# A change to a kernel

A Trainium2 kernel in Tile. Each change is traced through the code before it is run; then its result is given, and at the end why.

## The inputs

From the reference program:

~~~python
D_MODEL = 1024
BATCH = 1
SEQ = 2048
DEPTH = 1
MIX_WIDTH = D_MODEL
MLSTM_HEADS = 4
MLSTM_WIDTH = MIX_WIDTH // 2
MLSTM_V_DIM = MLSTM_WIDTH // MLSTM_HEADS
MLSTM_QK_DIM = MLSTM_V_DIM // 2
QK_WIDTH = MLSTM_HEADS * MLSTM_QK_DIM
QK_CONV = 4
CHUNK = 64
POOL_WIDTH = MIX_WIDTH - MLSTM_WIDTH
POOL_WINDOWS = (2, 4, 8, 16)
POOL_GROUPS = len(POOL_WINDOWS)
POOL_GROUP_DIM = POOL_WIDTH // POOL_GROUPS
D_FF = 2816
FFN_CONV = 3
EPS = 1e-6
SPLITS = (2 * QK_WIDTH,
          2 * QK_WIDTH + MLSTM_WIDTH,
          2 * QK_WIDTH + 2 * MLSTM_WIDTH,
          2 * QK_WIDTH + 2 * MLSTM_WIDTH + 2 * MLSTM_HEADS)
IN_WIDTH = SPLITS[-1] + POOL_WIDTH
kernel_name = "hymba_mlstm_multiscale_pool_convffn"
_drawn_inputs = setup_inputs
def setup_inputs(seed: int = 0) -> dict:
    key = jax.random.key(seed)
    ks = jax.random.split(key, 16)
    f32 = jnp.float32
    nrm = lambda k, shape, s: (jax.random.normal(k, shape, f32) * s).astype(f32)
    f_bias = jnp.broadcast_to(jnp.linspace(3.0, 6.0, MLSTM_HEADS, dtype=f32), (DEPTH, MLSTM_HEADS))
    b_gates = jnp.concatenate([nrm(ks[3], (DEPTH, MLSTM_HEADS), 0.1),
                               f_bias + nrm(ks[4], (DEPTH, MLSTM_HEADS), 0.1)], axis=-1)
    return {
        "x": nrm(ks[0], (BATCH, SEQ, D_MODEL), 1.0),
        "mix_norm": 1.0 + nrm(ks[1], (DEPTH, D_MODEL), 0.02),
        "w_in": nrm(ks[2], (DEPTH, D_MODEL, IN_WIDTH), D_MODEL ** -0.5),
        "b_gates": b_gates,
        "w_qk_conv": nrm(ks[5], (DEPTH, QK_CONV, 2 * QK_WIDTH), QK_CONV ** -0.5),
        "head_norm": 1.0 + nrm(ks[6], (DEPTH, MLSTM_WIDTH), 0.02),
        "w_pool": nrm(ks[7], (DEPTH, POOL_GROUPS, POOL_GROUP_DIM, POOL_GROUP_DIM), POOL_GROUP_DIM ** -0.5),
        "pool_scale": 1.0 + nrm(ks[8], (DEPTH, POOL_WIDTH), 0.02),
        "w_out": nrm(ks[9], (DEPTH, MIX_WIDTH, D_MODEL), MIX_WIDTH ** -0.5),
        "ffn_norm": 1.0 + nrm(ks[10], (DEPTH, D_MODEL), 0.02),
        "w_up": nrm(ks[11], (DEPTH, D_MODEL, 2 * D_FF), D_MODEL ** -0.5),
        "w_ffn_conv": nrm(ks[12], (DEPTH, FFN_CONV, 2 * D_FF), FFN_CONV ** -0.5),
        "b_ffn_conv": nrm(ks[13], (DEPTH, 2 * D_FF), 0.02),
        "w_down": nrm(ks[14], (DEPTH, D_FF, D_MODEL), D_FF ** -0.5),
        "final_norm": 1.0 + nrm(ks[15], (D_MODEL,), 0.02),
    }
def setup_inputs(seed=0):
    import zlib
    import numpy as np
    out = dict(_drawn_inputs(seed))
    spreads = {}
    factors = {'mix_norm': 3.136,
     'head_norm': 8.0,
     'pool_scale': 5.467,
     'ffn_norm': 4.608,
     'b_ffn_conv': 4.582,
     'final_norm': 2.864}
    for name, (base, spread) in spreads.items():
        noise = np.random.default_rng([zlib.crc32(name.encode()), seed]).standard_normal(out[name].shape)
        drawn = base * np.exp(spread * noise) if base else spread * noise
        out[name] = __import__('jax').numpy.asarray(drawn.astype(out[name].dtype))
    for name, factor in factors.items():
        out[name] = (out[name] * factor).astype(out[name].dtype)
    return out
~~~

## The kernel

This version passes the check below. Parts that the changes do not touch are left out, as marked.

~~~python
from contextlib import ExitStack
import concourse.bass as bass
import concourse.tile as tile
from concourse import mybir
F32 = mybir.dt.float32
F32R = mybir.dt.float32r
BF16 = mybir.dt.bfloat16
AF = mybir.ActivationFunctionType
ALU = mybir.AluOpType
AX = mybir.AxisListType
P = 128
SEQ = 2048
D = 1024
KT = D // P
BT = 512
NB = SEQ // BT
TT = BT // P
H = 4
DK = 64
DV = 128
VA = DV + 2
DFF = 2816
NJ = DFF // P
HT = 1024
HTT = HT // P
WINDOWS = (2, 4, 8, 16)
HALO = 16
EPS = 1e-6
V_MIX = 0
V_FFN = V_MIX + KT
V_HEAD = V_FFN + KT
V_PSC = V_HEAD + 4
V_QKC = V_PSC + 4
V_FC = V_QKC + 16
V_FB = V_FC + 2 * NJ * 3
V_BG = V_FB + 2 * NJ
V_N = V_BG + TT * 8
C_ID = 0
C_TRI = C_ID + P
C_TAB = C_TRI + P
C_N = C_TAB + 4 * HALO
GW = 32
NTMP = 6
NEG = -3.0e38
class Sides:
    def __init__(self):
        self.streams = []
    def add(self, steps, every=1):
        s = [steps, every, 0]
        self.streams.append(s)
        return s
    def tick(self):
        for s in list(self.streams):
            s[2] += 1
            if s[2] >= s[1]:
                s[2] = 0
                if next(s[0], self) is self:
                    self.streams.remove(s)
    def finish(self, *which):
        while any(s in self.streams for s in which or list(self.streams)):
            for s in which or list(self.streams):
                if s in self.streams and next(s[0], self) is self:
                    self.streams.remove(s)
def trunk(tc, x, xT, w_in, w_gate, w_pool, w_out, w_up, w_down, vecs, fin, cst, out):
    nc = tc.nc
    pe, act, dve, pool, sp = nc.tensor, nc.scalar, nc.vector, nc.gpsimd, nc.sync
    def f(ap):
        return ap.bitcast(F32)
    def split_h(h, src, scale=None):
        if scale is None:
            act.copy(out=h, in_=src)
        else:
            act.activation(h, src, AF.Copy, scale=scale)
    def split_l(h, l, src, scale=None):
        if scale is None:
            dve.tensor_tensor(out=l, in0=src, in1=f(h), op=ALU.subtract)
        else:
            dve.scalar_tensor_tensor(out=l, in0=src, scalar=scale, in1=f(h), op0=ALU.mult, op1=ALU.subtract)
    def split(h, l, src, scale=None):
        split_h(h, src, scale)
        split_l(h, l, src, scale)
    def products(o, terms, first=True, last=True):
        n = len(terms)
        for i, ((lh, ll), (rh, rl)) in enumerate(terms):
            pe.matmul(o, lhsT=lh, rhs=rh, start=first and i == 0, stop=False)
            pe.matmul(o, lhsT=lh, rhs=rl, start=False, stop=False)
            pe.matmul(o, lhsT=ll, rhs=rh, start=False, stop=last and i == n - 1)
    def paired_products(outs, terms, first=True):
        for n, (a, b) in enumerate(((0, 0), (0, 1), (1, 0))):
            for o, (l, r) in zip(outs, terms):
                pe.matmul(o, lhsT=l[a], rhs=r[b], start=first and n == 0, stop=n == 2)
    def parts(t, *idx):
        return t[(slice(None), 0) + idx], t[(slice(None), 1) + idx]
    sides = Sides()
    tick = sides.tick
    with ExitStack() as ctx:
        con = ctx.enter_context(tc.tile_pool(name="con", bufs=1, side="left"))
        psum = ctx.enter_context(tc.tile_pool(name="ps", bufs=2, space=bass.MemoryType.PSUM))
        dram = ctx.enter_context(tc.tile_pool(name="scr", bufs=1, space=bass.MemoryType.DRAM))
        sml = ctx.enter_context(tc.tile_pool(name="sml", bufs=2, side="left"))
        ctx.enter_context(tc.manual_schedule())
        def big():
            return psum.tile([P, 512], F32, tag="big", name="big", bufs=4)
        def bank(shape):
            return psum.tile(shape, F32, tag="mm", name="mm", bufs=2)
        def nbank(shape):
            return psum.tile(shape, F32, tag="num", name="num", bufs=2)
        def exp_ln_tables():
            act.preload_act_table_set("natural_log_exp_and_others")
        def wait(n):
            for _ in range(n):
                yield
        def rsqrt(ssq, n, scale, tables=False):
            v = sml.tile([P, n], F32, tag=f"rv{n}", name="rv")
            t = sml.tile([P, n], F32, tag=f"rt{n}", name="rt")
            y = sml.tile([P, n], F32, tag=f"ry{n}", name="ry")
            dve.tensor_scalar(v, ssq, scale, EPS, op0=ALU.mult, op1=ALU.add)
            if tables:
                exp_ln_tables()
            act.activation(t, v, AF.Ln)
            act.activation(y, t, AF.Exp, scale=-0.5)
            yield
            dve.tensor_tensor(out=t, in0=y, in1=y, op=ALU.mult)
            dve.tensor_tensor(out=t, in0=t, in1=v, op=ALU.mult)
            dve.tensor_scalar(t, t, -0.5, 1.5, op0=ALU.mult, op1=ALU.add)
            dve.tensor_tensor(out=y, in0=y, in1=t, op=ALU.mult)
            return y
        vec = con.tile([P, V_N], F32, name="vec")
        ident = con.tile([P, P], F32, name="ident")
        ones = con.tile([P, 1], F32, name="ones")
        ssq2 = con.tile([P, SEQ // P, 2], F32, name="ssq2")
        x2d = [dram.tile([P, D], F32, name=f"x2d{t}") for t in range(SEQ // P)]
        mix = tc.alloc_tile_pool(name="mix", bufs=1, side="left", reuse_waits="tile")
        sm1 = tc.alloc_tile_pool(name="sm1", bufs=2, side="right", reuse_waits="tile")
        ph1 = tc.alloc_tile_pool(name="ph1", bufs=1, side="right", reuse_waits="tile")
        hT = [ph1.tile([P, 2, BT], F32R, name=f"hT{k}") for k in range(KT)]
        mixT = [mix.tile([P, 2, BT], F32R, name=f"mixT{k}") for k in range(KT)]
# ... lines 138 to 144 left out
        def w_load(n):
            if n < len(units):
                raws[n] = mix.tile([P, 2, 512], F32, tag="wraw", name="wraw", bufs=2)
                sp.dma_start(raws[n], units[n])
        def w_split_h(n):
            if n < len(units):
                whl[n] = mix.tile([P, 2, 2, 512], F32R, tag="whl", name="whl", bufs=4)
                split_h(whl[n][:, 0], raws[n])
        def w_split_l(n):
            if n < len(units):
                split_l(whl[n][:, 0], whl[n][:, 1], raws.pop(n))
        used = [0]
        def project(op, evacuate, before=None):
            banks = [None] * 4
            for half in range(2):
# ... lines 160 to 180 left out
        flags = set()
        def until(*flag):
            while flag not in flags:
                yield
        def need(*flag):
            while flag not in flags:
                tick()
        free = {"mm": 2, "num": 2, "prs": 2, "tmp": NTMP, "kws": 1, "qss": 2}
        def take(ring, n=1):
            while free[ring] < n:
                yield
            free[ring] -= n
        def take_now(ring, n=1):
            while free[ring] < n:
                tick()
            free[ring] -= n
        def give(ring, n=1, lag=0):
            def later():
                yield from wait(lag)
                free[ring] += n
            if lag:
                sides.add(later())
            else:
                free[ring] += n
        def tmp():
            return ph1.tile([P, HALO + BT], F32, tag="tmp", name="tmp", bufs=NTMP)
        norm_r, norm_R = {}, {}
        def norm_scale(b):
            sq = sm1.tile([P, TT, 2], F32, tag="nsq", name="nsq")
            for t in range(TT):
                for i in range(2):
# ... lines 212 to 214 left out
                    if b or i:
                        yield from wait(2 if b else 1)
                    junk = ph1.tile([P, 512], BF16, tag="junk", name="junk")
                    act.activation(junk, xt[:, 0:512], AF.Square, accum_out=sq[:, t, i:i + 1])
                    give("tmp")
            ssq = sm1.tile([P, TT], F32, tag="nssq", name="nssq")
            dve.tensor_tensor(out=ssq, in0=sq[:, :, 0], in1=sq[:, :, 1], op=ALU.add)
            r = yield from rsqrt(ssq, TT, 1.0 / D)
            norm_r[b] = sm1.tile([P, TT], F32, tag="nr", name="nr")
            rs = sm1.tile([P, 2, TT], F32, tag="rs", name="rs")
            rh = sm1.tile([P, TT], F32R, tag="rh", name="rh")
# ... lines 226 to 231 left out
            dg = ph1.tile([P, 2, TT, P], F32R, tag="prs", name="prs", bufs=2)
            for i in range(2):
                dve.tensor_tensor(out=dg[:, i], in0=ident.unsqueeze(1).to_broadcast([P, TT, P]), in1=rs[:, i].unsqueeze(2).to_broadcast([P, TT, P]), op=ALU.mult)
            yield from wait(3)
            yield from take("mm")
            rp = bank([P, BT])
# ... lines 238 to 241 left out
            norm_R[b] = ph1.tile([P, BT], F32, tag="R", name="R", bufs=2)
# ... lines 243 to 245 left out
        def x_load(b, k):
            if b < NB and k < KT:
                xts[b, k] = ph1.tile([P, BT], F32, tag="xT", name="xT", bufs=2)
                sp.dma_start(xts[b, k], xT[b, k])
        def x_split(b, ks):
            for k in ks:
                g = vec[:, V_MIX + k:V_MIX + k + 1]
                xk = xts.pop((b, k))
                split_h(hT[k][:, 0], xk, g)
                yield
                split_l(hT[k][:, 0], hT[k][:, 1], xk, g)
                flags.add(("x", b, k))
                x_load(b, k + 2)
                yield
# ... lines 260 to 267 left out
        ones_r = ph1.tile([P, P], F32R, name="ones_r")
# ... lines 269 to 280 left out
        for _ in range(4):
            next(first)
        sides.add(first)
        tri = ph1.tile([P, P], F32R, name="tri")
        tab = ph1.tile([P, 4, HALO], F32, name="tab")
        cr = tmp()
        wgr = tmp()[:, 0:KT * 8].rearrange("p (k c) -> p k c", k=KT)
        wg = ph1.tile([P, KT, GW], F32R, name="wg")
        wpr = tmp()[:, 0:512]
        free["tmp"] -= 3
        wp = ph1.tile([P, 2, 512], F32R, name="wp")
        qk_halo = ph1.tile([P, 4, 3], F32, name="qk_halo")
        u = [ph1.tile([P, HALO + BT], F32, name=f"u{g}") for g in range(4)]
        C = ph1.tile([P, 2, VA], F32, name="C")
        c_now = ph1.tile([P, 2, 2, VA], F32R, tag="chl", name="chl", bufs=3)
        va = [ph1.tile([P, 2, H, VA], F32R, name=f"va{t}") for t in range(TT)]
        m_now = sm1.tile([1, TT + 1, H], F32, tag="mrow", name="mrow")
# ... lines 298 to 320 left out
        def in_op(b, channels):
            def op(w, kp, j, i):
                assert ("x", b, 2 * kp + j) in flags
                a, c = parts(hT[2 * kp + j]), parts(w, j)
                sl = slice(i * P, (i + 1) * P)
                if channels:
                    return (c[0][:, sl], c[1][:, sl]), a
                return (a[0][:, sl], a[1][:, sl]), c
            return op
        state = {}
        def gates(b):
            take_now("mm")
            gp = bank([GW, BT])
            for k in range(KT):
                for i in range(2):
                    pe.matmul(gp, lhsT=wg[:, k], rhs=hT[k][:, i], start=k == 0 and i == 0, stop=k == KT - 1 and i == 1)
            gl = ph1.tile([16, BT], F32, tag="gl", name="gl")
            act.copy(out=gl, in_=gp[0:16])
            give("mm")
            state["gl", b] = gl
            tick()
# ... lines 342 to 359 left out
        def in_phase(b):
            def qk_out(i, o):
# ... lines 362 to 364 left out
                if i == 0:
                    state["qk", b] = ph1.tile([P, 4, BT], F32, tag="qk", name="qk")
# ... lines 367 to 374 left out
            def v_out(t, o):
                if b:
                    need("hs", b - 1)
                split(va[t][:, 0, :, 0:DV], va[t][:, 1, :, 0:DV], o.rearrange("p (h c) -> p h c", h=H), norm_r[b][:, t:t + 1])
                flags.add(("v", b, t))
            def o_out(t, o):
                if b:
                    need("ho", b - 1)
                s = ph1.tile([P, 512], F32, tag=f"so{t}", name=f"so{t}")
                act.activation(s, o, AF.Copy, scale=norm_r[b][:, t:t + 1])
                state["so", b, t] = s
                if t == TT - 1:
                    for s in range(TT):
                        act.activation(state["so", b, s], state["so", b, s], AF.Sigmoid)
                    exp_ln_tables()
                    flags.add(("o", b))
            def u_out(g, o):
                if b:
                    need("pool", b - 1)
                dve.tensor_copy(u[g][:, 0:HALO], u[g][:, BT:BT + HALO])
                dve.tensor_tensor(out=u[g][:, HALO:], in0=o, in1=norm_R[b], op=ALU.mult)
# ... lines 396 to 407 left out
            def before(i):
                if i == 0 and b + 1 < NB:
                    sides.add(x_split(b + 1, range(KT)))
            project(in_op(b, True), u_out, before)
            flags.add(("u", b))
        def chain(b):
            nonlocal m_now
            gl = state.pop(("gl", b))
            yield from wait(3)
            yield from take("mm")
            gp = bank([P, TT, 16])
# ... lines 419 to 421 left out
            gt = sm1.tile([P, TT, 8], F32, tag="gt", name="gt")
# ... lines 423 to 427 left out
            lf = sm1.tile([P, TT, H], F32, tag="lf", name="lf")
            lfs = sm1.tile([P, 2, TT, H], F32R, tag="lfs", name="lfs")
            yield from until("qk", b)
            e = sm1.tile([P, TT, H], F32, tag="lfe", name="lfe")
            act.activation(e, gt[:, :, 4:8], AF.Abs)
            act.activation(e, e, AF.Exp, scale=-1.0)
            act.activation(e, e, AF.Ln, bias=ones)
            yield from wait(2)
            dve.scalar_tensor_tensor(out=lf, in0=gt[:, :, 4:8], scalar=0.0, in1=e, op0=ALU.min, op1=ALU.subtract)
            split_h(lfs[:, 0], lf)
            yield
            split_l(lfs[:, 0], lfs[:, 1], lf)
            yield from wait(3)
            yield from take("mm")
            bp = bank([P, TT * H])
# ... lines 443 to 445 left out
            bs = sm1.tile([P, TT * H], F32, tag="bs", name="bs")
            w = sm1.tile([P, TT * H], F32, tag="w", name="w")
            dve.tensor_copy(bs, bp)
            dve.tensor_tensor(out=w.rearrange("p (t h) -> p t h", t=TT), in0=gt[:, :, 0:4], in1=bs.rearrange("p (t h) -> p t h", t=TT), op=ALU.subtract)
            give("mm")
            yield from wait(2)
            yield from take("mm", 2)
            wt = bank([16, P])
# ... lines 454 to 457 left out
            ml = sm1.tile([16, P], F32, tag="ml", name="ml", bufs=1)
            br = sm1.tile([1, TT, H], F32, tag="br", name="br")
            dve.tensor_tensor_scan(ml, wt, ones[0:16].to_broadcast([16, P]), initial=NEG, op0=ALU.max, op1=ALU.mult)
            dve.tensor_copy(br.rearrange("p t h -> p (t h)"), bl)
            give("mm", 2)
            yield from wait(2)
            yield from take("mm")
            mp = bank([1, TT, H])
            pe.transpose(out=mp.rearrange("p t h -> p (t h)"), in_=ml[:, P - 1:P], identity=ident[0:16, 0:16])
            yield
            mr = sm1.tile([1, TT + 1, H], F32, tag="mrow", name="mrow")
# ... lines 469 to 472 left out
            give("mm")
            yield from wait(2)
            yield from take("mm")
            mc = bank([16, 1])
            pe.matmul(mc, lhsT=mr[:, 0:TT].rearrange("p t h -> p (t h)"), rhs=ones[0:1], start=True, stop=True)
            yield
            m = sm1.tile([16, 1], F32, tag="m", name="m")
            ng = sm1.tile([16, P], F32, tag="ng", name="ng", bufs=1)
            er = sm1.tile([16, P], F32, tag="er", name="er", bufs=1)
            rows = dram.tile([2, 16, P], F32, name=f"rows{b}")
# ... lines 483 to 487 left out
            give("mm")
            yield from wait(2)
            yield from take("mm")
            mt = bank([P, 16])
            pe.transpose(out=mt, in_=ng, identity=ident[0:16, 0:16])
            yield
            em = sm1.tile([P, 16], F32, tag="em", name="em")
# ... lines 495 to 502 left out
            spread(b, 1, rows)
            yield from wait(2)
            for c in range(TT):
                sides.add(chunk(b, c, w))
# ... lines 507 to 509 left out
        def spread(b, c, rows):
            mb = ph1.tile([P, H, P], F32, tag="mb", name="mb", bufs=2)
            eb = ph1.tile([P, 2, P], F32, tag="eb", name="eb", bufs=2)
            sp.dma_start(mb, rows[0, c * H:(c + 1) * H].partition_broadcast(P))
            for i in range(2):
                sp.dma_start(eb[i * DK:(i + 1) * DK], rows[1, c * H + i:(c + 1) * H:2].partition_broadcast(DK))
            state["spread", b, c] = mb, eb
        def chunk(b, c, w):
# ... lines 518 to 522 left out
            qks = ph1.tile([P, 2, 4, P], F32R, tag="qks", name="qks")
            split_h(qks[:, 0], qk[:, :, sl])
            dm = ph1.tile([P, H, P], F32, tag="dm", name="dm")
# ... lines 526 to 528 left out
            qs = ph1.tile([P, 2, P], F32, tag="qs", name="qs")
            qss = ph1.tile([P, 2, 2, P], F32R, tag="qss", name="qss", bufs=2)
            dec = sm1.tile([P, 2], F32, tag="dec", name="dec")
# ... lines 532 to 537 left out
            ek = sm1.tile([P, H], F32, tag="ek", name="ek")
# ... lines 539 to 547 left out
            kw = ph1.tile([P, H, DK], F32, tag="kw", name="kw")
            kws = ph1.tile([P, 2, 2, P], F32R, tag="kws", name="kws")
# ... lines 550 to 561 left out
            prs = ph1.tile([P, 2, H, P], F32R, tag="prs", name="prs", bufs=2)
# ... lines 563 to 578 left out
            c_now = ph1.tile([P, 2, 2, VA], F32R, tag="chl", name="chl", bufs=3)
# ... lines 580 to 589 left out
        def heads(b):
            for c in range(TT):
# ... lines 592 to 594 left out
                yield
                prs, qss, c_old = state.pop(("pq", b, c))
                so, em = state["so", b, c], state["em", b]
                nums = [nbank([P, 2, VA]) for _ in range(2)]
                rows = [slice(i * DK, (i + 1) * DK) for i in range(2)]
                for p in range(2):
                    for i in range(2):
                        products(nums[i][:, p], [(parts(prs, 2 * p + i), parts(va[c], 2 * p + i))], last=False)
                    paired_products([nums[i][:, p] for i in range(2)], [(parts(qss[q], p), parts(c_old[q], p)) for q in rows], first=False)
                give("prs")
                give("qss")
                yield
                den = sm1.tile([P, H], F32, tag="den", name="den")
                ssq = sm1.tile([P, H], F32, tag="hssq", name="hssq")
                rd = sm1.tile([P, H], F32, tag="rd", name="rd")
                for i in range(2):
                    act.activation(den[:, i::2], nums[i][:, :, DV], AF.Abs)
                dve.tensor_tensor(out=den, in0=den, in1=em[:, c * H:(c + 1) * H], op=ALU.max)
                dve.reciprocal(rd, den)
                for h in range(H):
                    junk = ph1.tile([P, P], BF16, tag="hjunk", name="hjunk")
                    act.activation(junk, nums[h % 2][:, h // 2, 0:DV], AF.Square, scale=rd[:, h:h + 1], accum_out=ssq[:, h:h + 1])
                yield
                r = yield from rsqrt(ssq, H, 1.0 / DV)
                dve.tensor_tensor(out=rd, in0=rd, in1=r, op=ALU.mult)
                for h in range(H):
                    s = so[:, h * P:(h + 1) * P]
                    dve.scalar_tensor_tensor(out=s, in0=nums[h % 2][:, h // 2, 0:DV], scalar=rd[:, h:h + 1], in1=s, op0=ALU.mult, op1=ALU.mult)
                give("num", 2, 1)
                yield
            flags.add(("hs", b))
        def pool_sums(b):
            yield from until("u", b)
            yield from until("hs", b)
            for g, win in enumerate(WINDOWS):
                s, m, lo = u[g], 1, HALO - win + 1
                while m < win:
                    lo += m
                    yield from take("tmp")
                    n = tmp()
                    pool.tensor_tensor(out=n[:, lo:], in0=s[:, lo:], in1=s[:, lo - m:HALO + BT - m], op=ALU.add)
                    if m > 1:
                        give("tmp")
                    s, m = n, 2 * m
                    yield
                yield from take("prs")
                yield
                if b == 0:
                    dve.tensor_tensor(out=s[:, HALO:2 * HALO], in0=s[:, HALO:2 * HALO], in1=tab[:, g], op=ALU.mult)
                dve.scalar_tensor_tensor(out=s[:, HALO:], in0=s[:, HALO:], scalar=1.0 / win, in1=u[g][:, HALO:], op0=ALU.mult, op1=ALU.subtract)
                d = ph1.tile([P, 2, BT], F32R, tag="prs", name="prs", bufs=2)
                split_h(d[:, 0], s[:, HALO:])
                yield
                split_l(d[:, 0], d[:, 1], s[:, HALO:])
                give("tmp")
                state["d", b, g] = d
                yield from wait(3)
                flags.add(("d", b, g))
        def pooling(b):
            yield from until("op", b - 1)
            for g in range(4):
                yield from until("d", b, g)
                yield from take("num")
                o = nbank([P, BT])
                gs = slice(g * P, (g + 1) * P)
                products(o, [((wp[:, 0, gs], wp[:, 1, gs]), parts(state.pop(("d", b, g))))])
                give("prs")
                yield
                split_h(mixT[4 + g][:, 0], o, vec[:, V_PSC + g:V_PSC + g + 1])
                yield
                split_l(mixT[4 + g][:, 0], mixT[4 + g][:, 1], o, vec[:, V_PSC + g:V_PSC + g + 1])
                give("num", 1, 1)
                flags.add(("mix", b, 4 + g))
            flags.add(("pool", b))
        def heads_out(b):
            yield from until("hs", b)
            hs = [state.pop(("so", b, t)) for t in range(TT)]
            yield from wait(2)
            for h in range(H):
                yield from take("mm")
                pt = bank([P, BT])
                for t in range(TT):
                    pe.transpose(out=pt[:, t * P:(t + 1) * P], in_=hs[t][:, h * P:(h + 1) * P], identity=ident)
                yield
                split_h(mixT[h][:, 0], pt, vec[:, V_HEAD + h:V_HEAD + h + 1])
                yield
                split_l(mixT[h][:, 0], mixT[h][:, 1], pt, vec[:, V_HEAD + h:V_HEAD + h + 1])
                give("mm", 1, 1)
                flags.add(("mix", b, h))
                yield
            flags.add(("ho", b))
        def out_proj(b, at=lambda hf: None):
            xr = {}
            def op(w, kp, j, i):
                need("mix", b, 2 * kp + j)
                a = parts(mixT[2 * kp + j])
                sl = slice(i * P, (i + 1) * P)
                return (a[0][:, sl], a[1][:, sl]), parts(w, j)
            for hf in range(2):
                cs = slice(hf * 512, (hf + 1) * 512)
                def load(t):
                    if t < TT:
                        g = b * TT + t
                        xr[t] = mix.tile([P, 512], F32, tag="xr", name="xr", bufs=3)
                        sp.dma_start(xr[t], x[g * P:(g + 1) * P, cs])
                def before(t):
                    if t == 0:
                        at(hf)
                        load(0)
                        load(1)
                def evacuate(t, o):
                    g = b * TT + t
                    dve.tensor_tensor(out=xr[t], in0=o, in1=xr[t], op=ALU.add)
                    junk = mix.tile([P, 512], BF16, tag="xjunk", name="xjunk")
                    act.activation(junk, xr[t], AF.Square, accum_out=ssq2[:, g, hf:hf + 1])
                    sp.dma_start(x2d[g][:, cs], xr[t])
                    load(t + 2)
                project(op, evacuate, before)
            flags.add(("op", b))
        flags.add(("op", -1))
        sides.add(setup())
        scales = {0: sides.add(norm_scale(0))}
        for b in range(NB):
            in_phase(b)
            sides.add(pool_sums(b))
            sides.add(pooling(b))
            if b == 0:
                sides.add(heads_out(b))
            elif b < NB - 1:
                out_proj(b - 1)
                sides.add(heads_out(b))
            else:
                def at(hf):
                    if hf:
                        sides.add(heads_out(b))
                out_proj(b - 1, at)
        ff1 = h2 = praw_halo = None
        def norm2(hh):
            t0 = hh * HTT
            s = sml.tile([P, HTT], F32, tag="s2", name="s2")
            dve.tensor_tensor(out=s, in0=ssq2[:, t0:t0 + HTT, 0], in1=ssq2[:, t0:t0 + HTT, 1], op=ALU.add)
            r = yield from rsqrt(s, HTT, 1.0 / D, tables=True)
            xs = {}
            def fetch(n):
                if n < HTT:
                    for i in range(2):
                        xs[n, i] = ff1.tile([P, 512], F32, tag="xn", name="xn", bufs=6)
                        sp.dma_start(xs[n, i], x2d[t0 + n // 2 * 2 + i][:, n % 2 * 512:(n % 2 + 1) * 512])
            def scale(n):
                if n < HTT:
                    for i in range(2):
                        t = n // 2 * 2 + i
                        pool.tensor_scalar(xs[n, i], xs[n, i], r[:, t:t + 1], 1.0, op0=ALU.mult, op1=ALU.mult)
            for n in range(3):
                fetch(n)
            yield from wait(2)
            for n in range(2):
                scale(n)
            yield from wait(2)
            for n in range(HTT):
                a, t = n // 4, n // 2 % 2 * 2
                yield from until("h2", hh, a)
                sl = slice(t * P, (t + 2) * P)
                for q in range(2):
                    kp = n % 2 * 4 + q * 2
                    yield from take("mm")
                    pt = bank([P, 2, 2 * P])
                    for k in range(2):
                        for i in range(2):
                            pe.transpose(out=pt[:, k, i * P:(i + 1) * P], in_=xs[n, i][:, (q * 2 + k) * P:(q * 2 + k + 1) * P], identity=ident)
                    if q == 0:
                        scale(n + 2)
                    else:
                        fetch(n + 3)
                    yield
                    for k in range(2):
                        split_h(h2[kp + k][a][:, 0, sl], pt[:, k], vec[:, V_FFN + kp + k:V_FFN + kp + k + 1])
                    yield
                    for k in range(2):
                        split_l(h2[kp + k][a][:, 0, sl], h2[kp + k][a][:, 1, sl], pt[:, k], vec[:, V_FFN + kp + k:V_FFN + kp + k + 1])
                    give("mm")
                if n % 4 == 3:
                    flags.add(("h2w", hh, a))
        uw, uraw, dw, draw = {}, {}, {}, {}
        NU = 2 * NJ * 2
        def up_load(n):
            if n < NU:
                uraw[n] = ff1.tile([P, KT, P], F32, tag="uraw", name="uraw", bufs=2)
                sp.dma_start(uraw[n], w_up[(n // 2) % NJ, n % 2])
        def up_h(n):
            if n < NU:
                uw[n] = ff1.tile([P, 2, KT, P], F32R, tag="uhl", name="uhl", bufs=3)
                split_h(uw[n][:, 0], uraw[n])
        def up_l(n):
            if n < NU:
                split_l(uw[n][:, 0], uw[n][:, 1], uraw.pop(n))
        def first_weights():
            for n in range(2):
                yield
                up_h(n)
                yield
                up_l(n)
                up_load(n + 2)
        def at(hf):
            nonlocal ff1, h2, praw_halo
            if hf == 0:
                need("pool", NB - 1)
                need("ho", NB - 1)
                ph1.release()
                sm1.release()
                ff1 = tc.alloc_tile_pool(name="ff1", bufs=1, side="right", reuse_waits="tile")
                h2 = [[ff1.tile([P, 2, 512], F32R, name=f"h2_{k}_{a}") for a in range(2)] for k in range(KT)]
                praw_halo = ff1.tile([P, 2 * NJ, 2], F32, name="praw_halo")
                dve.memset(praw_halo, 0.0)
                flags.update({("h2", 0, 0), ("h2", 0, 1)})
                up_load(0)
                up_load(1)
                sides.add(norm2(0))
                sides.add(first_weights(), every=4)
        out_proj(NB - 1, at)
        sides.finish()
        mix.release()
        ff2 = tc.alloc_tile_pool(name="ff2", bufs=1, side="left", reuse_waits="tile")
        fing = ff2.tile([P, D], F32, name="fing")
        acts, acc = {}, {}
        def down_load(n):
            if n < 2 * NJ:
                draw[n] = ff2.tile([P, D], F32, tag="draw", name="draw", bufs=2)
                j = n % NJ
                sp.dma_start(draw[n], w_down[j * P:(j + 1) * P, :])
        def down_split(n):
            if n < 2 * NJ:
                dw[n] = ff2.tile([P, 2, D], F32R, tag="dhl", name="dhl", bufs=3)
                split_h(dw[n][:, 0], draw[n])
                yield
                split_l(dw[n][:, 0], dw[n][:, 1], draw.pop(n))
                yield
        def acc_load(hh, t):
            acc[hh, t] = ff2.tile([P, D], F32, tag=f"acc{t}", name=f"acc{t}")
            sp.dma_start(acc[hh, t], x2d[hh * HTT + t])
        def activate(hh, j, a, pre, y, ah):
            cs = slice(a * 512, (a + 1) * 512)
            for gv in range(2):
                ch = gv * NJ + j
                yield from until("up", hh, j, a, gv)
                for n in (1, 0):
                    tap = vec[:, V_FC + 3 * ch + n:V_FC + 3 * ch + n + 1]
                    dve.scalar_tensor_tensor(out=y[gv], in0=pre[gv][:, n + a * 512:n + (a + 1) * 512], scalar=tap, in1=y[gv], op0=ALU.mult, op1=ALU.add)
                if a == 1 and hh == 0:
                    dve.tensor_copy(praw_halo[:, ch], pre[gv][:, HT:HT + 2])
                if gv == 0:
                    act.activation(y[0], y[0], AF.Silu)
                yield
            dve.tensor_tensor(out=y[0], in0=y[0], in1=y[1], op=ALU.mult)
            split_h(ah[:, 0, cs], y[0])
            yield
            split_l(ah[:, 0, cs], ah[:, 1, cs], y[0])
        def up(hh, j):
            m = 2 * (hh * NJ + j)
            ws = [uw.pop(m), uw.pop(m + 1)]
            ah = acts[hh, j] = ff2.tile([P, 2, HT], F32R, tag="ah", name="ah", bufs=3)
            pre = [ff2.tile([P, 2 + HT], F32, tag="praw", name="praw", bufs=2) for _ in range(2)]
            for gv in range(2):
                dve.tensor_copy(pre[gv][:, 0:2], praw_halo[:, gv * NJ + j])
            for a in range(2):
                y = [ff2.tile([P, 512], F32, tag="y", name="y", bufs=5) for _ in range(2)]
                sides.add(activate(hh, j, a, pre, y, ah))
                for gv in range(2):
                    ch = gv * NJ + j
                    need("h2w", hh, a)
                    o = big()
                    for kp in range(KT // 2):
                        products(o, [(parts(ws[gv], k), parts(h2[k][a])) for k in (2 * kp, 2 * kp + 1)], first=kp == 0, last=kp == KT // 2 - 1)
                        if kp < KT // 2 - 1:
                            tick()
                    act.copy(out=pre[gv][:, 2 + a * 512:2 + (a + 1) * 512], in_=o)
                    act.activation(y[gv], o, AF.Identity, scale=vec[:, V_FC + 3 * ch + 2:V_FC + 3 * ch + 3], bias=vec[:, V_FB + ch:V_FB + ch + 1])
                    flags.add(("up", hh, j, a, gv))
                    if a == 1 and gv == 0:
                        sides.add(up_next(m + 3))
                    tick()
                if j == NJ - 1 and hh == 0:
                    flags.add(("h2", 1, a))
        def up_next(n):
            up_h(n)
            yield
            up_l(n)
            up_load(n + 2)
            yield
        def down(hh, js):
            n0 = hh * NJ
            ws = [dw.pop(n0 + j) for j in js]
            ha = [acts.pop((hh, j)) for j in js]
            for t in range(HTT):
                sl = slice(t * P, (t + 1) * P)
                a = acc[hh, t]
                for hf in range(2):
                    cs = slice(hf * 512, (hf + 1) * 512)
                    o = (nbank, bank)[hf]([P, 512])
                    products(o, [((q[:, 0, sl], q[:, 1, sl]), (w[:, 0, cs], w[:, 1, cs])) for q, w in zip(ha, ws)])
                    dve.tensor_tensor(out=a[:, cs], in0=o, in1=a[:, cs], op=ALU.add)
                    tick()
                if js[-1] == NJ - 1:
                    sides.add(final(hh, t))
        def final(hh, t):
            a = acc[hh, t]
            ssq = sml.tile([P, 1], F32, tag="fssq", name="fssq")
            junk = ff2.tile([P, D], BF16, tag="y", name="y", bufs=5)
            act.activation(junk, a, AF.Square, accum_out=ssq)
            r = yield from rsqrt(ssq, 1, 1.0 / D, tables=hh == 0 or t == 0)
            dve.scalar_tensor_tensor(out=a, in0=a, scalar=r, in1=fing, op0=ALU.mult, op1=ALU.mult)
            g = hh * HTT + t
            sp.dma_start(out[g * P:(g + 1) * P, :], a)
            if hh == 0:
                acc_load(1, t)
        def prepare(hh, js):
            for j in js:
                yield from down_split(hh * NJ + j)
                down_load(hh * NJ + j + 2)
        down_load(0)
        down_load(1)
        for t in range(HTT):
            acc_load(0, t)
        sp.dma_start(fing, fin.partition_broadcast(P))
        for hh in range(2):
            for j in range(NJ):
                n = 2 * (hh * NJ + j)
                if j == NJ - 2 and hh == 0:
                    sides.add(norm2(1))
                sides.add(up_next(n + 2))
                if j % 2:
                    sides.add(prepare(hh, (j - 1, j)), every=4)
                up(hh, j)
                if j % 2 == 0 and j:
                    down(hh, (j - 2, j - 1))
            sides.finish() if hh else None
            down(hh, (NJ - 2,))
            down(hh, (NJ - 1,))
        sides.finish()
        ff2.release()
        ff1.release()
def kernel(**inputs):
    import numpy as np
    import concourse.bacc as bacc
    from concourse.bass_utils import run_bass_kernel_spmd
    def arr(name):
        return np.asarray(inputs[name], dtype=np.float32)
    def cols(v):
        return v.reshape(-1, P).T
# ... lines 944 to 947 left out
    vecs = np.concatenate([
        cols(arr("mix_norm")[0]), cols(arr("ffn_norm")[0]), cols(arr("head_norm")[0]), cols(arr("pool_scale")[0]),
        taps.reshape(4, 4, P).transpose(2, 1, 0).reshape(P, 16),
        ftaps.reshape(3, 2 * NJ, P).transpose(2, 1, 0).reshape(P, 2 * NJ * 3),
        cols(arr("b_ffn_conv")[0]),
        np.broadcast_to(arr("b_gates"), (P, TT, 8)).reshape(P, TT * 8),
# ... lines 954 to 959 left out
    arrays = {
# ... lines 961 to 965 left out
        "w_out": arr("w_out")[0].reshape(KT // 2, 2, P, 2, 512).transpose(3, 0, 2, 1, 4),
        "w_up": arr("w_up")[0].reshape(KT, P, 2, NJ, P).transpose(3, 2, 1, 0, 4),
        "w_down": arr("w_down")[0],
        "vecs": vecs,
# ... lines 970 to 974 left out
    args = [nc.dram_tensor(f"in_{n}", a.shape, F32, kind="ExternalInput").ap() for n, a in arrays.items()]
    o = nc.dram_tensor("out_0", (SEQ, D), F32, kind="ExternalOutput").ap()
# ... lines 977 to 981 left out
~~~

## The check

Each version is built for the chip and then run in the instruction-level simulator with its race detector on. The run must end, and the outputs must be finite and agree with the reference within bounds. A version can fail by a data race, a semaphore race, a deadlock, NaN or inf, wrong values, a read of memory that it has not written, or a refusal by the build. The simulator fills memory that was never written with NaN and refuses most reads of bytes that still belong to an earlier tile. Tile gives a tile its slot at its first write; tiles of one tag take their slots in the order in which the code first writes them, while other ready work may be reordered; a deadlock over slots is found when the kernel is built. The race detector takes semaphore waits and drains, with what follows from them, as order. Queue order serves between TensorE's matmuls and transposes, except in the row-tile case below; on another engine it does not order a compute instruction's write after an earlier compute instruction's read, whatever the distance. It also counts as data races, when nothing orders them, two engines on one PSUM bank and 32-partition quadrant, reads included; two matmuls from different row tiles of one tiling mode into one bank and quadrant; and two Pool instructions in which different Q7 cores both read or both write the same 16 partitions, the cores being counted from each operand's start partition. A wait on an engine's compute instruction covers its earlier compute instructions. Most reads of SBUF or PSUM bytes last written under another tensor's name are refused, padding included.

## Change 1, to the kernel above

~~~diff
--- before.py
+++ after.py
@@ -729,52 +729,52 @@
                         sides.add(heads_out(b))
                 out_proj(b - 1, at)
         ff1 = h2 = praw_halo = None
-        def norm2(hh):
+        r2 = {}
+        def scale2(hh):
             t0 = hh * HTT
             s = sml.tile([P, HTT], F32, tag="s2", name="s2")
             dve.tensor_tensor(out=s, in0=ssq2[:, t0:t0 + HTT, 0], in1=ssq2[:, t0:t0 + HTT, 1], op=ALU.add)
-            r = yield from rsqrt(s, HTT, 1.0 / D, tables=True)
-            xs = {}
-            def fetch(n):
-                if n < HTT:
-                    for i in range(2):
-                        xs[n, i] = ff1.tile([P, 512], F32, tag="xn", name="xn", bufs=6)
-                        sp.dma_start(xs[n, i], x2d[t0 + n // 2 * 2 + i][:, n % 2 * 512:(n % 2 + 1) * 512])
-            def scale(n):
-                if n < HTT:
-                    for i in range(2):
-                        t = n // 2 * 2 + i
-                        pool.tensor_scalar(xs[n, i], xs[n, i], r[:, t:t + 1], 1.0, op0=ALU.mult, op1=ALU.mult)
-            for n in range(3):
-                fetch(n)
-            yield from wait(2)
-            for n in range(2):
-                scale(n)
-            yield from wait(2)
-            for n in range(HTT):
+            r = yield from rsqrt(s, HTT, 1.0 / D)
+            r2[hh] = con.tile([P, HTT], F32, name=f"r2{hh}")
+            dve.tensor_copy(r2[hh], r)
+        xs = {}
+        def fetch(hh, n):
+            if n < HTT:
+                for i in range(2):
+                    t = n // 2 * 2 + i
+                    xs[n, i] = ff1.tile([P, 512], F32, tag="xn", name="xn", bufs=6)
+                    sp.dma_start(xs[n, i], x2d[hh * HTT + t][:, n % 2 * 512:(n % 2 + 1) * 512])
+                    pool.tensor_scalar(xs[n, i], xs[n, i], r2[hh][:, t:t + 1], 1.0, op0=ALU.mult, op1=ALU.mult)
+        def norm2(hh, odd):
+            ring, new = (("mm", bank), ("num", nbank))[odd]
+            for n in range(odd, HTT, 2):
                 a, t = n // 4, n // 2 % 2 * 2
                 yield from until("h2", hh, a)
                 sl = slice(t * P, (t + 2) * P)
                 for q in range(2):
                     kp = n % 2 * 4 + q * 2
-                    yield from take("mm")
-                    pt = bank([P, 2, 2 * P])
+                    yield from take(ring)
+                    pt = new([P, 2, 2 * P])
                     for k in range(2):
                         for i in range(2):
                             pe.transpose(out=pt[:, k, i * P:(i + 1) * P], in_=xs[n, i][:, (q * 2 + k) * P:(q * 2 + k + 1) * P], identity=ident)
-                    if q == 0:
-                        scale(n + 2)
-                    else:
-                        fetch(n + 3)
                     yield
                     for k in range(2):
                         split_h(h2[kp + k][a][:, 0, sl], pt[:, k], vec[:, V_FFN + kp + k:V_FFN + kp + k + 1])
+                    if q:
+                        fetch(hh, n + 3)
                     yield
                     for k in range(2):
                         split_l(h2[kp + k][a][:, 0, sl], h2[kp + k][a][:, 1, sl], pt[:, k], vec[:, V_FFN + kp + k:V_FFN + kp + k + 1])
-                    give("mm")
-                if n % 4 == 3:
-                    flags.add(("h2w", hh, a))
+                    give(ring)
+                if n % 4 >= 2:
+                    flags.add(("h2w", hh, a, odd))
+        def norm2_start(hh):
+            for n in range(3):
+                fetch(hh, n)
+            yield from wait(4)
+            for odd in range(2):
+                sides.add(norm2(hh, odd))
         uw, uraw, dw, draw = {}, {}, {}, {}
         NU = 2 * NJ * 2
         def up_load(n):
@@ -809,9 +809,13 @@
                 flags.update({("h2", 0, 0), ("h2", 0, 1)})
                 up_load(0)
                 up_load(1)
-                sides.add(norm2(0))
+                def start():
+                    yield from scale2(0)
+                    yield from norm2_start(0)
+                sides.add(start())
                 sides.add(first_weights(), every=4)
         out_proj(NB - 1, at)
+        sides.add(scale2(1))
         sides.finish()
         mix.release()
         ff2 = tc.alloc_tile_pool(name="ff2", bufs=1, side="left", reuse_waits="tile")
@@ -833,7 +837,6 @@
             acc[hh, t] = ff2.tile([P, D], F32, tag=f"acc{t}", name=f"acc{t}")
             sp.dma_start(acc[hh, t], x2d[hh * HTT + t])
         def activate(hh, j, a, pre, y, ah):
-            cs = slice(a * 512, (a + 1) * 512)
             for gv in range(2):
                 ch = gv * NJ + j
                 yield from until("up", hh, j, a, gv)
@@ -846,22 +849,24 @@
                     act.activation(y[0], y[0], AF.Silu)
                 yield
             dve.tensor_tensor(out=y[0], in0=y[0], in1=y[1], op=ALU.mult)
-            split_h(ah[:, 0, cs], y[0])
-            yield
-            split_l(ah[:, 0, cs], ah[:, 1, cs], y[0])
-        def up(hh, j):
+            split_h(ah[:, 0], y[0])
+            yield
+            split_l(ah[:, 0], ah[:, 1], y[0])
+            flags.add(("ah", hh, j, a))
+        def up(hh, j, middle=lambda: None):
             m = 2 * (hh * NJ + j)
             ws = [uw.pop(m), uw.pop(m + 1)]
-            ah = acts[hh, j] = ff2.tile([P, 2, HT], F32R, tag="ah", name="ah", bufs=3)
             pre = [ff2.tile([P, 2 + HT], F32, tag="praw", name="praw", bufs=2) for _ in range(2)]
             for gv in range(2):
                 dve.tensor_copy(pre[gv][:, 0:2], praw_halo[:, gv * NJ + j])
             for a in range(2):
-                y = [ff2.tile([P, 512], F32, tag="y", name="y", bufs=5) for _ in range(2)]
+                ah = acts[hh, j, a] = ff2.tile([P, 2, 512], F32R, tag="ah", name="ah", bufs=7)
+                y = [ff2.tile([P, 512], F32, tag="y", name="y", bufs=4) for _ in range(2)]
                 sides.add(activate(hh, j, a, pre, y, ah))
                 for gv in range(2):
                     ch = gv * NJ + j
-                    need("h2w", hh, a)
+                    for odd in range(2):
+                        need("h2w", hh, a, odd)
                     o = big()
                     for kp in range(KT // 2):
                         products(o, [(parts(ws[gv], k), parts(h2[k][a])) for k in (2 * kp, 2 * kp + 1)], first=kp == 0, last=kp == KT // 2 - 1)
@@ -875,6 +880,8 @@
                     tick()
                 if j == NJ - 1 and hh == 0:
                     flags.add(("h2", 1, a))
+                if a == 0:
+                    middle()
         def up_next(n):
             up_h(n)
             yield
@@ -884,29 +891,60 @@
         def down(hh, js):
             n0 = hh * NJ
             ws = [dw.pop(n0 + j) for j in js]
-            ha = [acts.pop((hh, j)) for j in js]
+            last = js[-1] == NJ - 1
+            if last:
+                ssq = sml.tile([P, HTT, 2], F32, tag="fssq", name="fssq")
+                if hh == 0:
+                    sides.add(finals(ssq))
             for t in range(HTT):
-                sl = slice(t * P, (t + 1) * P)
+                if t % 4 == 0:
+                    for j in js:
+                        need("ah", hh, j, t // 4)
+                    ha = [acts.pop((hh, j, t // 4)) for j in js]
+                sl = slice(t % 4 * P, (t % 4 + 1) * P)
                 a = acc[hh, t]
                 for hf in range(2):
                     cs = slice(hf * 512, (hf + 1) * 512)
-                    o = (nbank, bank)[hf]([P, 512])
+                    o = big()
                     products(o, [((q[:, 0, sl], q[:, 1, sl]), (w[:, 0, cs], w[:, 1, cs])) for q, w in zip(ha, ws)])
                     dve.tensor_tensor(out=a[:, cs], in0=o, in1=a[:, cs], op=ALU.add)
+                    if last:
+                        act.activation(o, a[:, cs], AF.Square, accum_out=ssq[:, t, hf:hf + 1])
                     tick()
-                if js[-1] == NJ - 1:
-                    sides.add(final(hh, t))
-        def final(hh, t):
-            a = acc[hh, t]
-            ssq = sml.tile([P, 1], F32, tag="fssq", name="fssq")
-            junk = ff2.tile([P, D], BF16, tag="y", name="y", bufs=5)
-            act.activation(junk, a, AF.Square, accum_out=ssq)
-            r = yield from rsqrt(ssq, 1, 1.0 / D, tables=hh == 0 or t == 0)
-            dve.scalar_tensor_tensor(out=a, in0=a, scalar=r, in1=fing, op0=ALU.mult, op1=ALU.mult)
+                if last:
+                    flags.add(("sq", hh, t))
+                    if hh:
+                        sides.add(final(ssq, t))
+        def store(hh, t, r, hf):
+            a, cs = acc[hh, t], slice(hf * 512, (hf + 1) * 512)
+            dve.scalar_tensor_tensor(out=a[:, cs], in0=a[:, cs], scalar=r, in1=fing[:, cs], op0=ALU.mult, op1=ALU.mult)
             g = hh * HTT + t
-            sp.dma_start(out[g * P:(g + 1) * P, :], a)
-            if hh == 0:
+            sp.dma_start(out[g * P:(g + 1) * P, cs], a[:, cs])
+        def finals(ssq):
+            yield from until("sq", 0, HTT - 1)
+            s = sml.tile([P, HTT], F32, tag="s2", name="s2")
+            dve.tensor_tensor(out=s, in0=ssq[:, :, 0], in1=ssq[:, :, 1], op=ALU.add)
+            r = yield from rsqrt(s, HTT, 1.0 / D, tables=True)
+            for t in range(HTT):
+                for hf in range(2):
+                    yield
+                    store(0, t, r[:, t:t + 1], hf)
                 acc_load(1, t)
+        def final(ssq, t):
+            v = sml.tile([P, 1], F32, tag="fv", name="fv")
+            z = sml.tile([P, 1], F32, tag="fz", name="fz")
+            y = sml.tile([P, 1], F32, tag="fy", name="fy")
+            dve.scalar_tensor_tensor(out=v, in0=ssq[:, t, 0:1], scalar=EPS * D, in1=ssq[:, t, 1:2], op0=ALU.add, op1=ALU.add)
+            if t == 0:
+                exp_ln_tables()
+            act.activation(z, v, AF.Ln, scale=1.0 / D)
+            act.activation(y, z, AF.Exp, scale=-0.5)
+            yield
+            dve.scalar_tensor_tensor(out=z, in0=y, scalar=v, in1=y, op0=ALU.mult, op1=ALU.mult)
+            dve.tensor_scalar(z, z, -0.5 / D, 1.5, op0=ALU.mult, op1=ALU.add)
+            dve.tensor_tensor(out=y, in0=y, in1=z, op=ALU.mult)
+            for hf in range(2):
+                store(1, t, y, hf)
         def prepare(hh, js):
             for j in js:
                 yield from down_split(hh * NJ + j)
@@ -919,17 +957,25 @@
         for hh in range(2):
             for j in range(NJ):
                 n = 2 * (hh * NJ + j)
-                if j == NJ - 2 and hh == 0:
-                    sides.add(norm2(1))
+                if j == NJ - 1 and hh == 0:
+                    sides.add(norm2_start(1))
                 sides.add(up_next(n + 2))
+                if j == NJ - 1:
+                    def middle():
+                        down(hh, (j - 3, j - 2))
+                        sides.add(prepare(hh, (j,)), every=2)
+                    sides.add(prepare(hh, (j - 1,)), every=4)
+                    up(hh, j, middle)
+                    continue
                 if j % 2:
                     sides.add(prepare(hh, (j - 1, j)), every=4)
-                up(hh, j)
-                if j % 2 == 0 and j:
+                if j == 0 and hh:
+                    up(hh, j, lambda: down(0, (NJ - 2, NJ - 1)))
+                else:
+                    up(hh, j)
+                if j % 2 == 0 and 0 < j < NJ - 2:
                     down(hh, (j - 2, j - 1))
-            sides.finish() if hh else None
-            down(hh, (NJ - 2,))
-            down(hh, (NJ - 1,))
+        down(1, (NJ - 2, NJ - 1))
         sides.finish()
         ff2.release()
         ff1.release()
~~~

### Trace

1. Hunks in order.
- `norm2` becomes `scale2` (new `con` tiles `r20`, `r21`), a shared `xs`/`fetch` (tag `xn`, 6 slots), and two `norm2(hh, odd)` streams on rings `mm` and `num`.
- `at` starts scale2(0) and the streams. `scale2(1)` runs before `mix.release()`.
- `ah` becomes [P,2,512], 7 slots, keyed (hh,j,a). `y` drops to 4 slots. New flags are `("ah",…)`, `("h2w",hh,a,odd)` and `("sq",hh,t)`.
- `down` uses `big()` and writes squares into PSUM `o`. `finals`/`final`/`store` replace the old `final`.
- The driver moves the last downs into `middle`.

2. Are the `ssq2` halves written before `scale2(1)`? `evacuate` writes `accum_out=ssq2[:, g, hf:hf + 1]` inside `project`, whose body is partly left out. The printed `project(in_op(b, True), u_out, before)` is followed directly by `flags.add(("u", b))`, and `pool_sums` reads `u` on that flag, which fits evacuations being emitted before return. `scale2(1)` is added after `out_proj(NB - 1, at)`, so it reads written columns.

3. Tables: `scale2` omits the preload. The last Sigmoid of block 3 was followed by `exp_ln_tables()`. Afterwards come Copy, Square, Abs, Ln and Exp, and Silu starts only after `sides.finish()`. Both calls therefore find the ln/exp set. In `finals`, the preload, Ln and Exp are emitted with no yield between them. `final` preloads at t=0; the last Silu, of (1,21,1), was emitted in the tick after its gv=0 matmuls, before the last `down`.

4. `xn` slots and the shared `xs`. Start: n=0,1,2 take 6 tiles. Even stream: n=0 at q=1 calls fetch(3). Odd stream: n=1 at q=1 calls fetch(4) in the same tick. Each q costs two yields in both streams, and the `until("h2",hh,a)` flags are set outside ticks, so both wake together. Even n=2 fetches 5, odd n=3 fetches 6, even n=4 fetches 7. Could n=4 read a stale `xs[4,i]` of hh=0? It would if the even stream ran ahead. It could do so only if `take` blocked the odd one. By then `need("pool", NB - 1)` and `need("ho", NB - 1)` have passed, and nothing else takes `mm` or `num`; a lagged give merely delays briefly, well before the start. Every fetch(n+3) follows the transposes of n, so a slot always has its last reader already emitted, under rotation as well.

5. Scaling: Pool now follows the DMA directly, reading `r2[hh]`. r2[0] is written before `yield from norm2_start(0)`, r2[1] before `sides.finish()` ends. The operands are SBUF only, and each Q7 core stays on its own 16 partitions. `nbank([P,2,256])` is 512 fp32, one 2 KiB bank; big 4 + mm 2 + num 2 = 8 banks.

6. Flags: n=2,6 and 3,7 satisfy `n % 4 >= 2`, giving a=0 and 1 for each parity. `up` needs both. For hh=1, h2[..][0] is overwritten only after `("h2",1,0)`, set after the a=0 matmuls of j=21 and before `middle()`. The streams advance on the 16 ticks of that `down`.

7. `y` with 4 slots. Each gv gives 3 ticks plus one at the end. activate(a) handles gv0 at its end tick and gv1 at its end tick, then multiply and `split_h` at the next a's first tick, `split_l` at the second. The next `y` write comes after three ticks. At most two pairs could be held, and the older one's readers are emitted: no cycle in the ACT queue. `praw` readers of a=1, gv=1 are likewise emitted in the final tick of `up`, before the next `up` writes the halo.

8. `ah` with 7 slots. After an ordinary up(j): j-2 and j-1 hold 4, (j,0) is the 5th, (j,1) lands inside `down` as the 6th. At the tail no down follows j=20: 18, 19, 20 hold 6. ah(21,0) is the 7th, written at the first tick of `middle`'s down(18,19). ah(21,1) would be the 8th, but its `split_h` comes after that whole down, which frees 4. Crossing halves: 20 and 21 hold 4, ah(1,0,0) makes 5, then down(0,(20,21)) frees 4. Seven suffice.

9. `dhl` with 3 slots. At j=21: 18 and 19 live, prepare((20,), every=4) writes the third at tick 4. Index 21 is prepared only after down(18,19): `split_h` at tick 2, `split_l` at tick 4 of the eight in a=1. Both exist when popped. The draws of 22 and 23 follow from `down_load(... + 2)`. The same counts hold for 42 and 43 before down(1,(20,21)). Its `need("ah",1,21,1)` is met by ticks.

10. `act.activation(o, a[:, cs], AF.Square, …)` into PSUM: is it legal and ordered? The output is fp32, and the Trainium skill's PSUM page allows ScalarE 4-byte writes. The DVE add reads `o` and writes `a[:, cs]`; ACT reads that `a`, so it waits for the add, and no two engines share the bank at once. The next user of the `big` slot waits on its release.

11. Final norms. `finals` waits for `("sq",0,7)`, by which time every `ssq` column is written. `acc_load(1,t)` comes after both stores of t; about 17 ticks are needed, and 8+32 pass before down(1,(0,1)). `final`: v = D·(mean+EPS), Ln with scale 1/D, Exp −0.5, then the correction 1.5 − 0.5·v·y²/D; the algebra matches. Each `final` ends within the two ticks of the next t, so `fv`/`fz`/`fy` with 2 slots hold. hf halves write disjoint columns of `out`.

12. Space, bytes per partition. ff2: 4096 + 8192 + 24576 + 32768 + 28672 + 8256 + 8192 = 114752. ff1: 65536 + 352 + 12288 + 8192 + 24576 = 110944. con: 992 + 512 + 32 + 128 + 64 = 1728. sml: rv/rt/ry for 4 and 8 columns 384, s2 64, fssq 128, fv/fz/fy 192 = 768. The sum is 228192 against 229376 (224 KiB), 1184 below it. The old version stood near 226016, already above the 208 KiB that would remain with 16 KiB of descriptor scratch reserved, so a reserve of that size is not in force here. A further small reserve could still bite. Late growth of `con` under `mix` is like the late `sml` tags.

13. Weighing: no fault was found. The riskiest new access is ah(21,1) in a seven-slot ring, closed by `down(hh, (j - 3, j - 2))` running in `middle` before a=1. The remaining doubt is the narrow space margin and the unseen `project`. The forecast is that the version passes.

Verdict before the run: it passes the check (chance of passing: 85 in 100).

### Result

The version passed the check.

## Why change 1 passed

A near version deadlocked:

~~~text
DeadlockException: Deadlock detected!
Tile dhl_11282 (needed by I-11283, InstTensorCopy from kernel.py::71) is waiting for a slot of tag 'dhl' (without tag= or offset=, a tile's tag is its name) of pool 'ff2' (bufs=3); all of that tag's slots are held by dhl_10862, dhl_10932, dhl_11182.
Tile xn_11367 (needed by I-11368, InstDMACopy from kernel.py::746) is waiting for a slot of tag 'xn' (without tag= or offset=, a tile's tag is its name) of pool 'ff1' (bufs=6); all of that tag's slots are held by xn_11150, xn_11153, xn_11286, xn_11289, xn_11294, xn_11297.
[cut]
~~~

From that version to this one:

~~~diff
--- before.py
+++ after.py
@@ -910,6 +910,5 @@
                     dve.tensor_tensor(out=a[:, cs], in0=o, in1=a[:, cs], op=ALU.add)
                     if last:
-                        junk = ff1.tile([P, 512], F32, tag="xn", name="xn", bufs=6)
-                        act.activation(junk, a[:, cs], AF.Square, accum_out=ssq[:, t, hf:hf + 1])
+                        act.activation(o, a[:, cs], AF.Square, accum_out=ssq[:, t, hf:hf + 1])
                     tick()
                 if last:
@@ -962,9 +961,14 @@
                     sides.add(norm2_start(1))
                 sides.add(up_next(n + 2))
+                if j == NJ - 1:
+                    def middle():
+                        down(hh, (j - 3, j - 2))
+                        sides.add(prepare(hh, (j,)), every=2)
+                    sides.add(prepare(hh, (j - 1,)), every=4)
+                    up(hh, j, middle)
+                    continue
                 if j % 2:
                     sides.add(prepare(hh, (j - 1, j)), every=4)
-                if j == NJ - 1:
-                    up(hh, j, lambda: down(hh, (NJ - 4, NJ - 3)))
-                elif j == 0 and hh:
+                if j == 0 and hh:
                     up(hh, j, lambda: down(0, (NJ - 2, NJ - 1)))
                 else:
~~~

The tightest place is `dhl` (`bufs=3`) around `middle`. `down(hh, (j - 3, j - 2))` reads weights 18 and 19 to its last matmul, and `prepare(hh, (j - 1,))` adds 20. Here `prepare(hh, (j,))` is added only after that `down` is emitted, so the slot for 21 depends only on earlier matmuls.

In the near version, `prepare(hh, (j - 1, j))` with `every=4` writes 20's high part at tick 4 and its low part at tick 8. At tick 12 it writes 21's high part. The a=0 half of `up` has 8 ticks, so tick 12 is the fourth of the 16 in `down`. `split_l` of 21 follows at the eighth. Eight DVE adds come after it, and the four `big` banks cannot turn over without them. The matmuls that would release 18 and 19 therefore never finish.

The message has `dhl_11282`, needed by an `InstTensorCopy`, facing three holders; they are likely 18, 19 and 20, and the copy 21's `split_h`. The waiting `xn` load is likely a consequence: the norm copies queue on ACT behind it. The rule comes from the code and the message: a slot is freed only by its tile's last access, here a read. The old kernel emitted `down` for 18 and 19 after `up` of 20, before 21 was prepared.

On a chip. No chip run of this version is shown, and a pass in the simulator leaves that open.

The trace in hindsight. Step 9 decided it: three slots, 20 at tick 4, 21 only after the whole `down`, with `split_h` at tick 2 and `split_l` at tick 4 of a=1. Those counts hold.

Step 8's seven `ah` slots and step 12's sum recount: 114752 + 110944 + 1728 + 768 = 228192, 1184 below 229376.

Step 13 put the greatest risk on `ah`; the near run shows `dhl` failing at the same call, which step 9 had closed.

Step 2 inferred the order inside `project`, partly left out. Step 12 left the reserve and the late `con` tiles to the builder; the pass settles both for the build, as it does the narrow space margin.

To carry over. When a call that reads ring tiles is moved inside a loop body where side streams tick, count in ticks when the stream first writes one tile more than the ring holds. That write must be emitted after the last reader of the slot it takes, if that reader needs work queued behind the write.
